# A change to a kernel

A Trainium2 kernel in raw Bass. Each change is traced through the code before it is run; then its result is given, and at the end why.

## The inputs

From the reference program:

~~~python
D_MODEL = 1024
BATCH = 1
SEQ = 256
DEPTH = 1
CHUNK = 64
N_META = 16
N_HEADS = 8
HEAD_DIM = 64
V_HEAD_DIM = 2 * HEAD_DIM
ATT_QK = N_HEADS * 2 * HEAD_DIM
ATT_V = N_HEADS * V_HEAD_DIM
CONV_CH = D_MODEL
CONV_K = 31
D_FF = 2816
FFN_CONV_K = 3
QB = 128
NEG_INF = -1e30
IN_COLS = 2 * ATT_QK + ATT_V + 2 * CONV_CH + 2 * D_MODEL
N_MEM = 256
EPS = 1e-6
NEG = -1e30
A_HEADS = 16
A_HEAD_DIM = 64
A_WIDTH = A_HEADS * A_HEAD_DIM
MOBA_BLOCK = 256
MOBA_TOPK = 3
MOBA_Q_CHUNK = 32
ROPE_THETA = 10000.0
B_HEADS = 8
B_KEY_DIM = 128
B_VAL_DIM = D_MODEL // B_HEADS
B_KEY_WIDTH = B_HEADS * B_KEY_DIM
B_VAL_WIDTH = B_HEADS * B_VAL_DIM
HGRN_CHUNK = 64
X_HEADS = 4
X_HEAD_DIM = D_MODEL // X_HEADS
FFN_HIDDEN = ((8 * D_MODEL + 3 * 256 - 1) // (3 * 256)) * 256
IN_WIDTHS = (A_WIDTH, A_WIDTH, A_WIDTH, B_KEY_WIDTH, B_KEY_WIDTH, B_VAL_WIDTH, B_VAL_WIDTH, D_MODEL, D_MODEL)
IN_WIDTH = A_WIDTH * 3 + B_KEY_WIDTH * 2 + B_VAL_WIDTH * 2 + D_MODEL * 2
def setup_inputs(seed=0):
    out = dict(first_inputs(seed))
    for name, value in second_inputs(seed + 1).items():
        if name != "x":
            out[name + "_2"] = value
    return out
def setup_inputs(seed=0):
    import zlib
    import numpy as np
    out = dict(_drawn_inputs(seed))
    spreads = {}
    factors = {'lambda_k1': 3.355,
     'lambda_q2': 3.542,
     'conv_dw_b': 3.691,
     'conv_ln_b': 6.857,
     'ffn_dw_b': 3.499,
     'norm_mix_g_2': 5.071,
     'hgrn_lb_logits_2': 3.103,
     'hgrn_norm_g_2': 8.0,
     'norm_x_g_2': 8.0,
     'norm_mem_g_2': 8.0,
     'norm_ffn_g_2': 16.42,
     'final_norm_g_2': 7.768}
    for name, (base, spread) in spreads.items():
        noise = np.random.default_rng([zlib.crc32(name.encode()), seed]).standard_normal(out[name].shape)
        drawn = base * np.exp(spread * noise) if base else spread * noise
        out[name] = __import__('jax').numpy.asarray(drawn.astype(out[name].dtype))
    for name, factor in factors.items():
        out[name] = (out[name] * factor).astype(out[name].dtype)
    return out
~~~

## The kernel

This version passes the check below. Parts that the changes do not touch are left out, as marked.

~~~python
from contextlib import ExitStack
import concourse.bass as bass
from concourse import mybir
F32 = mybir.dt.float32
F32R = mybir.dt.float32r
I32 = mybir.dt.int32
ALU = mybir.AluOpType
ACT = mybir.ActivationFunctionType
AX = mybir.AxisListType.X
P = 128
D = 1024
KB = D // P
SEQ = 256
# ... lines 14 to 17 left out
TQ = T1 - Q0
HEADS = 8
HD = 64
CHUNK = 64
TAPS = 31
# ... lines 23 to 45 left out
AT = {}
# ... lines 47 to 112 left out
    def bank(self, phase, t):
        return self.at[phase][7][t]
# ... lines 115 to 118 left out
STREAM = Stream()
CREDITED = ("tile_read", "bank_full", "bank_read", "probs_ready", "level_ready", "decay_ready", "conv_ready", "conv_added", "act_ready")
INPUTS = {"mix1": 0, "mem": 1, "mixed1": 2, "ffn1": 3, "mix2": 4, "oh": 5, "mixed2": 6, "cross": 7, "ffn2": 8}
# ... lines 122 to 138 left out
class Tally:
    def __init__(self, engine):
        self.engine, self.base, self.inside, self.i, self.body = engine, {}, {}, None, {}
    def before(self, sem, k=1):
        v = self.now(sem)
        (self.base if self.i is None else self.inside)[sem.name] = \
            (self.base if self.i is None else self.inside).get(sem.name, 0 if self.i is not None else credit(sem.name)) + k
        return v
    def next(self, sem, k=1):
        self.before(sem, k)
        return self.now(sem)
    def now(self, sem, but=0):
        v = self.base.get(sem.name, credit(sem.name)) - but
        if self.i is not None:
            v = self.i * self.body.get(sem.name, 0) + (v + self.inside.get(sem.name, 0))
        return v
# ... lines 155 to 164 left out
def hold(eng, sem, value):
    if not (isinstance(value, int) and value <= 0):
        eng.wait_ge(sem, value)
def blocks_kernel(nc, a):
    ctx = ExitStack()
    with ctx:
# ... lines 171 to 176 left out
        def sem(name):
            return ctx.enter_context(nc.semaphore(name))
# ... lines 179 to 182 left out
        xT = sb("xT", [P, KB, T1])
        sq = sb("sq", [P, KB, T1])
# ... lines 185 to 189 left out
        gates, att = branch[:, 0:2 * KB, :], branch[:, 2 * KB:3 * KB, :]
        act = sb("act", [P, FT, SEQ])
        work = sb("work", [P, 4864])
# ... lines 193 to 197 left out
        x_high = rounded("x_high", [P, KB, T1], "xT")
        x_low = rounded("x_low", [P, KB, TQ], "glu")
# ... lines 200 to 205 left out
        mixed_high = rounded("mixed_high", [P, KB, TQ], "act")
        ya_high = rounded("ya_high", [P, KB, SEQ], "branch", 2 * KB * TQ)
        ya_low = rounded("ya_low", [P, KB, SEQ], "conv")
        oh_high = rounded("oh_high", [P, KB, SEQ], "res")
        oh_low = rounded("oh_low", [P, KB, SEQ], "act", KB * SEQ)
# ... lines 211 to 214 left out
        ps = ctx.enter_context(nc.psum_tensor("ps", [P, 8, 512], F32))
        def carve(region, at, *shape):
            n = 1
            for d in shape:
                n *= d
            flat = region[:, at:at + n]
            if len(shape) == 1:
                return flat
            if len(shape) == 2:
                return flat.rearrange("p (a b) -> p a b", b=shape[1])
            return flat.rearrange("p (a b c) -> p a b c", b=shape[1], c=shape[2])
        def col(name, j=0, n=1):
            return table[:, AT[name] + j:AT[name] + j + n] if isinstance(j, int) else \
                table[:, bass.ds(j + AT[name], n)]
        ones, ident = col("ones", 0, P), col("ident", 0, P)
# ... lines 230 to 256 left out
        og = carve(actf, 0, KB, SEQ)
        oh = carve(actf, 2048, KB, SEQ)
# ... lines 259 to 261 left out
        k_r = carve(work, 512, 2, SEQ)
        rope_t = carve(work, 1024, 2, SEQ)
        vA = carve(work, 1536, 2, CW)
        iN = carve(work, 2048, 2, CW)
        p2 = carve(work, 2560, 3 * P)
        p2T = carve(work, 2944, 3 * P)
        tanh_q = carve(work, 3328, 2, SEQ)
        qh = carve(work, 3840, 2, SEQ)
# ... lines 270 to 275 left out
        ql = carve(sqf, 1024, len(LEVELS), P)
        kx = carve(sqf, 1920, P)
        amat = carve(actf, 4096, 3, P)
# ... lines 279 to 286 stand in the diff
        pX = carve(work, 0, 2, SEQ)
        pXT = carve(work, 512, 2, SEQ)
        nmax, rsum, rden, coef = (small[:, 2 * j:2 * j + 2] for j in range(4))
# ... lines 290 to 292 left out
        hgrn_g = small[:, 88:96]
# ... lines 294 to 300 left out
        tile_read = [sem(f"tile_read{b}") for b in range(4)]
        bank_full = {b: sem(f"bank_full{b}") for b in range(2, 9)}
        bank_read = {b: sem(f"bank_read{b}") for b in range(2, 8)}
        dve_step, act_step, pool_step = sem("dve_step"), sem("act_step"), sem("pool_step")
        consts_ready = sem("consts_ready")
        squared, rooted, normed = sem("squared"), sem("rooted"), sem("normed")
# ... lines 307 to 315 left out
        mixed = sem("mixed")
        tap0, gate_act = sem("tap0"), sem("gate_act")
        act_ready = [sem("act_ready0"), sem("act_ready1")]
        sigmoid_ready, forget_ready, log_ready, cum_ready, lb_exp = sem("sigmoid_ready"), sem("forget_ready"), sem("log_ready"), sem("cum_ready"), sem("lb_exp")
# ... lines 320 to 326 stand in the diff
        def spread(x, width):
            return x.rearrange("p (j o) -> p j o", o=1).to_broadcast([x.shape[0], x.shape[1], width])
        def splits_between(phase, then):
            return [(phase, 2, 2, 3), (phase, 3, 4, 5), (then, 0, 6, 7), (then, 1, 8, 8)]
        def low_half(eng, phase, i, c, half):
            slot, p = STREAM.at[phase][5][c % len(STREAM.at[phase][5])], STREAM.parity(phase, c)
            cols = slice(half * HALF_CHUNK, (half + 1) * HALF_CHUNK)
            eng.wait_ge(split_high, STREAM.split(phase, i, c) * 2 - half)
            eng.tensor_tensor(parts[:, LOW - HIGH + p, cols], ring[:, slot, cols], parts[:, p, cols].bitcast(F32), ALU.subtract)\
# ... lines 336 to 338 left out
        def _(sp):
# ... lines 340 to 344 left out
            def load(phase, i, c, free):
                first, _, _, _, _, slots, _, _ = STREAM.at[phase]
                for sem_, value in free:
                    sp.wait_ge(sem_, value)
                sp.dma_start(ring[:, slots[c], :], a["weights"][i * len(slots) + (first + c)]).then_inc(landed[slots[c]], 16)
# ... lines 350 to 372 left out
            for k in range(0, KB, 2):
                sp.wait_ge(normed, NORMS["out"] * KB + k + 2)
                sp.dma_start(a["out"][:, k:k + 2, :], xT[:, k:k + 2, 0:SEQ]).then_inc(out_sent, 16)
            sp.wait_ge(out_sent, 64)
# ... lines 377 to 386 stand in the diff
                    if ready is not None and t == 0:
                        pe.wait_ge(ready[0], ready[1] + k)
# ... lines 389 to 391 left out
            def by_token(phase, i, t, first, src, extra=None):
# ... lines 393 to 401 left out
                for k in range(KB):
                    mm = pe.matmul(ps[:, b, 0:CW], src(k, first, P), ring[:, slot, k * CW:(k + 1) * CW],
# ... lines 404 to 411 left out
            def norm_sum_of_two(width, which, src=sq, bank=4):
                hold(pe, rooted, n.before(rooted))
                hold(pe, bank_read[bank], n.now(bank_read[bank]))
                pe.wait_ge(summed, SUMS[which])
                pe.matmul(ps[:, bank, 0:width], ones, src[:, 0, 0:width], start=True, stop=False)
                pe.wait_ge(squared, n.next(squared, KB))
# ... lines 418 to 430 left out
            def token_sum_of_two(width, which):
                token_sums(((0, lambda: pe.wait_ge(summed, SUMS[which])),
                            (KB - 1, lambda: pe.wait_ge(squared, n.next(squared, KB)))), width)
# ... lines 434 to 479 left out
            def split_raw(phase, which, high_x, low_x, width):
                high, low = weight_parts(phase, 0)
                banks = [STREAM.bank(phase, e) for e in range(2)]
                def products(w, x, ks, ready=None, begin=False, end=False):
                    for k in ks:
                        if ready:
                            pe.wait_ge(ready, INPUTS[which] * KB + k + 1)
# ... lines 487 to 500 left out
                products(high, high_x, last, x_high_ready)
                products(low, high_x, last)
                products(high, low_x, last, x_low_ready, end=True)
            def split_late(phase, high_x, low_x, width, which, late):
                high, low = weight_parts(phase, 0)
                banks = [STREAM.bank(phase, e) for e in range(2)]
                def products(w, x, ks, begin=False, end=False):
                    for k in ks:
                        for e in range(2):
                            mm = pe.matmul(ps[:, banks[e], 0:width], w[:, k * CW + e * P:k * CW + e * P + P],
                                           x[:, k, 0:width], start=begin and k == 0, stop=end and k == KB - 1)
                            if end and k == KB - 1:
                                mm.then_inc(tile_done, 1)
                pe.wait_ge(split_high, STREAM.split(phase, 0, 0) * 2)
                for e in range(2):
# ... lines 516 to 521 stand in the diff
                products(high, low_x, range(KB - late))
                wait_low(phase, 0, 0)
# ... lines 524 to 530 stand in the diff
                    for k in range(KB):
                        if ready:
                            pe.wait_ge(ready, first + k + 1)
                        for e in es:
                            mm = pe.matmul(ps[:, banks[e], 0:width], w[:, k * CW + e * P:k * CW + e * P + P],
                                           x[:, k, first_token:first_token + width], start=begin and k == 0,
                                           stop=end and k == KB - 1)
                            if end and k == KB - 1:
                                mm.then_inc(tile_done, 1)
                if first is not None:
                    pe.wait_ge(split_high, STREAM.split(phase, i, c) * 2)
                    for e in range(2):
                        hold(pe, tile_read[banks[e]], STREAM.before(phase, i, 2 * c + e))
                    products((0, 1), high, x_high, begin=True, ready=x_high_ready)
                    wait_low(phase, i, c)
                    products((0, 1), low, x_high)
# ... lines 547 to 552 stand in the diff
            inverse_spread(5, T1)
            def scores1(u):
                h, i = u // 2, u % 2
# ... lines 556 to 577 left out
            def heads1(i, start=False):
                def proj(t):
# ... lines 580 to 585 left out
                    else:
                        pe.wait_ge(x_low_ready, 2 * KB)
# ... lines 588 to 644 left out
            def head_sums(src, width, ready, first=None):
                for b in range(4, 8):
                    hold(pe, bank_read[b], n.before(bank_read[b]))
                    pe.wait_ge(ready, n.next(ready) if first is None else first + b - 3)
                    pe.matmul(ps[:, b, 0:width], ones, src(b - 4), start=True, stop=True).then_inc(bank_full[b], 1)
# ... lines 650 to 670 left out
                tile("conv_out", 0, t, lambda k: conv[:, k, :], TQ, ready=(conv_act, 1))
            last_products = split_late("mix_out1", mixed_high, x_high, TQ, "mixed1", 1)
# ... lines 673 to 839 left out
                proj(15)
                n.leave(4)
            last_products = split_late("branch_a", ya_high, ya_low, SEQ, None, 2)
# ... lines 843 to 857 stand in the diff
            def scores_x(h):
                hold(pe, bank_read[4], n.before(bank_read[4]))
# ... lines 860 to 899 left out
            last_products = split_late("cross_out", ox_high, ox_low, SEQ, None, 2)
# ... lines 901 to 905 left out
            token_sums([(0, lambda: pe.wait_ge(summed, SUMS["last"])),
                        (6, lambda: pe.wait_ge(squared, n.next(squared, 7))),
                        (7, lambda: pe.wait_ge(squared, n.next(squared)))], SEQ)
            inverse_spread(4, SEQ)
        @block.scalar
        def _(sc):
            n = Tally("scalar")
            def act_fn(out, src, fn, sem_, **kw):
                ins = sc.activation(out, src, fn, **kw)
                ins.then_inc(sem_, 1)
                n.before(sem_)
                return ins
            def copy_tile(phase, i, t, out, src, scale=1.0, fn=ACT.Copy):
                b = STREAM.bank(phase, t)
                sc.wait_ge(tile_done, STREAM.done(phase, i, t))
                sc.activation(out, src, fn, scale=scale).then_inc(tile_read[b], 1)
            def root_of_mean(bank, width, count, eps, out, sem_):
                sc.wait_ge(bank_full[bank], n.next(bank_full[bank]))
                sc.activation(out, ps[:, bank, 0:width], ACT.Sqrt, bias=col(eps) if isinstance(eps, str) else eps,
                              scale=1.0 / count).then_inc(sem_, 1)
# ... lines 926 to 930 left out
            def high_parts(phase, i, c, free):
                slot, p = STREAM.at[phase][5][c % len(STREAM.at[phase][5])], STREAM.parity(phase, c)
                sc.wait_ge(landed[slot], STREAM.landed(phase, i, c))
                if free is not None:
                    sc.wait_ge(tile_done, free)
# ... lines 936 to 955 left out
            def exps1(u):
# ... lines 957 to 959 left out
                for m in range(2):
                    ins = sc.activation(ps[:, 4 + m, 0:width], ps[:, 4 + m, 0:width], ACT.Exp, bias=nmax[:, m:m + 1],
# ... lines 962 to 973 left out
            def heads1(i, start=False):
# ... lines 975 to 1007 left out
                sc.activation(vN[:, 1, :], ps[:, bk, 0:CW], ACT.Copy).then_inc(tile_read[bk], 1)
# ... lines 1009 to 1056 left out
            sc.activation(aMT[0:META, :, :], ps[0:META, 6, 0:LEAD * HEADS].rearrange("p (h q) -> p h q", q=LEAD),
                          ACT.Copy).then_inc(meta_T, 1)
            mem_v(4)
            sc.wait_ge(bank_full[7], n.next(bank_full[7]))
            sc.activation(att[:, :, 0:LEAD], ps[:, 7, 0:LEAD * HEADS].rearrange("p (h q) -> p h q", q=LEAD),
                          ACT.Copy).then_inc(bank_read[7], 1)
# ... lines 1063 to 1070 left out
            for j in range(4):
                root_of_mean(4 + j, TQ, P, "eps6", att_root[:, 0, j * TQ:(j + 1) * TQ], bank_read[4 + j])
            mem_v(5)
            root_of_mean(CONV_BANK, TQ, D, "eps5", root[:, 0:TQ], bank_read[CONV_BANK])
            for j in range(4):
                root_of_mean(4 + j, TQ, P, "eps6", att_root[:, 1, j * TQ:(j + 1) * TQ], bank_read[4 + j])
            mem_v(6)
            for k in range(KB):
# ... lines 1079 to 1081 left out
                sc.activation(conv[:, k, :], conv[:, k, :], ACT.Silu, scale=col("conv_ln_w", k),
                              bias=col("conv_ln_b", k)).then_inc(conv_act, 1)
            for t in range(KB):
                if t == 2:
                    high_parts("mix_out1", 0, 0, STREAM.done("mem_v", 0, 5))
# ... lines 1087 to 1093 stand in the diff
                    if d + 2 < 8:
                        high_parts(down, (d + 2) // 4, (d + 2) % 4, free[d])
                    else:
                        high_parts(down + "_end", 0, d + 2 - 8, free[d])
                    if between and d == 2:
                        between()
            def squares_of_sum(phase, src, then=None, raw=None, weight=None):
                load_table(ACT.Sqrt)
                for t in range(KB + 1):
# ... lines 1103 to 1105 left out
                    if t < KB:
                        b = STREAM.bank(phase, t)
                        sc.wait_ge(tile_read[b], STREAM.before(phase, 0, t) + 1)
                        act_fn(sq[:, t, 0:src(t).shape[-1]], src(t), ACT.Square, squared)
                        if raw is not None:
                            sc.activation(raw[:, t, 0:SEQ], src(t), ACT.Copy, scale=col(weight, t)).then_inc(x_high_ready, 1)
# ... lines 1112 to 1121 left out
            def ahead(phase, i, c, up):
                free = STREAM.done(phase, i, 2 * c + 1)
# ... lines 1124 to 1127 left out
            def ffn_taps(up, weights):
                def group(phase, i, j, g):
                    hold(sc, act_ready[g % 2], n.before(act_ready[g % 2], 2))
                    for e in range(4):
# ... lines 1132 to 1135 left out
                        act_fn(taps[:, 4 * (g % 2) + e, :], ps[:, bk, 0:SEQ], ACT.Identity, tap0,
                               scale=table[:, bass.ds(w * 3 + AT["ffn_dw_w"], 1)] if not isinstance(w, int) else col("ffn_dw_w", 3 * w),
                               bias=table[:, bass.ds(w + AT["ffn_dw_b"], 1)] if not isinstance(w, int) else col("ffn_dw_b", w))
# ... lines 1139 to 1207 left out
            def turned2():
                sc.wait_ge(bank_full[5], n.next(bank_full[5]))
                hold(sc, bank_full[8], n.now(bank_full[8]))
                sc.activation(p2T, ps[:, 5, 0:3 * P], ACT.Copy).then_inc(bank_read[5], 1)
                n.next(bank_full[8])
            def output2(i, s):
                sc.wait_ge(bank_full[8], n.now(bank_full[8]))
                sc.activation(ya_high[:, i * 2 + s, :], ps[:, VALUE_BANKS[s], 0:SEQ], ACT.Copy).then_inc(ya_rounded, 1)
            def hgrn_output(i, h):
                n.next(bank_full[3])
                sc.wait_ge(bank_full[3], n.next(bank_full[3]))
                sc.activation(oh[:, i * 2 + h, :], ps[:, 3, 0:SEQ], ACT.Copy).then_inc(bank_read[3], 1)
            sc.wait_ge(cum_ready, 2)
            with sc.Fori(0, 4) as i:
# ... lines 1222 to 1226 left out
                def tanh2(t, out, sem_):
                    sc.wait_ge(tile_done, STREAM.done("heads2", i, t))
                    sc.activation(out, ps[:, STREAM.bank("heads2", t), 0:SEQ], ACT.Tanh, scale=0.5).then_inc(sem_, 1)
# ... lines 1230 to 1273 left out
                copy2(12, gates[:, i * 2 + KB, 0:SEQ], fn=ACT.Tanh, scale=0.5)
# ... lines 1275 to 1277 left out
                copy2(13, gates[:, i * 2 + KB + 1, 0:SEQ], fn=ACT.Tanh, scale=0.5)
# ... lines 1279 to 1285 left out
                n.leave(4)
            load_table(ACT.Sqrt)
            sc.wait_ge(bank_read[3], 1 + 1 + 2 * HEADS)
# ... lines 1289 to 1304 stand in the diff
            high_parts("branch_b", 0, 1, STREAM.done("branch_a", 0, 7))
            for t in range(KB + 1):
                if t in (0, 2):
                    high_parts("branch_b", 0, t // 2 + 2, STREAM.done("branch_b", 0, t + 1))
                if t in (5, 8):
# ... lines 1310 to 1316 stand in the diff
                sc.wait_ge(max_ready, n.next(max_ready))
                for blk in range(2):
                    ins = sc.activation(pX[:, blk, :], ps[:, 4, blk * SEQ:(blk + 1) * SEQ], ACT.Exp,
                                        bias=nmax[:, blk:blk + 1], accum_out=rsum[:, blk:blk + 1])
                ins.then_inc(bank_read[4], 1)
            def turned_x(h):
                sc.wait_ge(bank_full[5], n.next(bank_full[5]))
                hold(sc, bank_full[6], n.now(bank_full[6]))
                sc.activation(pXT.rearrange("p a b -> p (a b)"), ps[:, 5, :], ACT.Copy).then_inc(bank_read[5], 1)
            def output_x(h):
                sc.wait_ge(bank_full[6], n.next(bank_full[6]))
                sc.activation(ox_high[:, 2 * h:2 * h + 2, :], ps[:, 6, :].rearrange("p (e t) -> p e t", t=SEQ), ACT.Copy)\
                  .then_inc(ox_rounded, 1)
# ... lines 1330 to 1368 left out
        def _(ve):
            n = Tally("vector")
            def step(ins):
                ins.then_inc(dve_step, 1)
                ve.wait_ge(dve_step, n.next(dve_step))
            def token_inverses(roots, columns):
                ve.wait_ge(token_rooted, roots)
                ve.reciprocal(token_root[:, 0:columns], token_root[:, 0:columns]).then_inc(token_inverse, 1)
# ... lines 1377 to 1384 left out
            def add_squares(which, src, width):
                for k in range(1, KB - 1):
                    ve.wait_ge(squared, SQUARES[which] * KB + k + 1)
                    ins = ve.tensor_tensor(src[:, 0, 0:width], src[:, 0, 0:width], src[:, k, 0:width], ALU.add)
                    if k < KB - 2:
                        step(ins)
                    else:
                        ins.then_inc(summed, 1)
# ... lines 1393 to 1442 left out
            def pair(j):
                return slice(j, j + 2) if isinstance(j, int) else bass.ds(j, 2)
            def conv_lead(j):
                w = col("conv_dw_w", j * TAPS, 2 * TAPS).rearrange("p (t k) -> p t k", k=TAPS)
                for l in range(LEAD):
                    ins = ve.tensor_tensor(lead_t[:, l, :, :], glu[:, pair(j), Q0 + l:Q0 + l + TAPS], w, ALU.mult)
                step(ins)
                step(ve.reduce_sum(lead_s, lead_t.rearrange("p l t k -> p t l k"), AX))
                bias = col("conv_dw_b", j, 2)
                step(ve.tensor_tensor(conv[:, pair(j), 0:LEAD], lead_s, spread(bias, LEAD), ALU.add))
            def conv_taps(j, first, end):
                for k in range(first, end):
                    for h in range(2):
# ... lines 1456 to 1463 left out
                        elif k < TAPS - 1:
                            ve.wait_ge(dve_step, n.now(dve_step, 1))
                            ve.scalar_tensor_tensor(acc, u, w, acc, ALU.mult, ALU.add).then_inc(dve_step, 1)
                            n.before(dve_step)
                        else:
                            ve.wait_ge(dve_step, n.now(dve_step, 1 - h))
# ... lines 1470 to 1519 left out
            ve.scalar_tensor_tensor(aM[0:LEAD, :, :], sM[0:LEAD, HEADS:, :], neg_lam[0:LEAD, :], sM[0:LEAD, 0:HEADS, :],
                                    ALU.mult, ALU.add).then_inc(meta_probs, 1)
# ... lines 1522 to 1524 left out
            for k in range(KB):
                ve.scalar_tensor_tensor(conv[:, k, :], ps[:, CONV_BANK, 0:TQ], -1.0 / D, conv[:, k, :], ALU.mult, ALU.add)\
                  .then_inc(centered, 1)
            add_squares("conv", xT, TQ)
            def gate_heads(g):
                heads = att[:, 4 * g:4 * g + 4, :].rearrange("p h t -> p (h t)")
                r_g = att_root[:, g, :]
                step(ve.reciprocal(r_g, r_g))
                step(ve.scalar_tensor_tensor(heads, heads, sub_w, r_g, ALU.mult, ALU.mult))
                ve.scalar_tensor_tensor(heads, gates[:, 4 * g:4 * g + 4, :].rearrange("p h t -> p (h t)"), 1.0, heads,
                                        ALU.add, ALU.mult).then_inc(att_gated, 1)
            n.next(bank_full[CONV_BANK])
            ve.wait_ge(bank_read[CONV_BANK], n.next(bank_read[CONV_BANK]))
            step(ve.reciprocal(rinv[:, 0:TQ], root[:, 0:TQ]))
# ... lines 1539 to 1547 stand in the diff
                if t == 2:
                    ve.wait_ge(bank_read[7], 1 + 4 * 4 + 1 + 2)
                    gate_heads(1)
# ... lines 1551 to 1560 stand in the diff
            def add_tiles(phase, dst, width, then=None, raw=None, low=None, weight=None, which=None):
                def low_raw(t):
                    ve.wait_ge(x_high_ready, INPUTS[which] * KB + t + 1)
                    ve.scalar_tensor_tensor(low[:, t, 0:SEQ], dst(t), col(weight, t), raw[:, t, 0:SEQ].bitcast(F32),
                                            ALU.mult, ALU.subtract).then_inc(x_low_ready, 1)
                for t in range(KB + 1):
                    if raw is not None and t == KB:
# ... lines 1568 to 1593 left out
            def tables1():
# ... lines 1595 to 1610 left out
                ve.tensor_tensor(lb_t[:, 8:16], l1, lb_t[:, 16:24], ALU.subtract).then_inc(consts_ready, 1)
# ... lines 1612 to 1623 left out
                step(ve.tensor_tensor(both_eps, col("eps6"), col("eps6"), ALU.mult))
                step(ve.tensor_scalar(both_col[:, :, 0], both_col[:, :, 0], col("eps6"), None, ALU.add))
# ... lines 1626 to 1686 left out
            def cumulate(i):
                for h in range(2):
                    for half in range(2):
                        part = bT[:, i * 2 + h, half * P:half * P + P]
                        ins = ve.tensor_tensor_scan(part, ones, part, 0.0, ALU.mult, ALU.add)
# ... lines 1692 to 1710 left out
            def place(l, bank, at, sem_):
                m = LEVELS[l]
                ve.sem_inc(place_waited, 1)
                ins = ve.copy_predicated(halves(diag, m)[:, :, 1, :], masks[:, l, :].rearrange("p (b m) -> p b m", m=m),
# ... lines 1715 to 1756 left out
            def silu2(i, t, x, tanh, out):
                b = STREAM.bank("heads2", t)
                ve.wait_ge(tanh_ready, n.next(tanh_ready))
                ve.scalar_tensor_tensor(out, tanh, 1.0, ps[:, b, 0:SEQ], ALU.add, ALU.mult).then_inc(tile_read[b], 1)
            def low_values(i, s):
                ve.wait_ge(ya_rounded, i * 2 + (s + 1))
                ve.tensor_tensor(ya_low[:, i * 2 + s, :], ps[:, VALUE_BANKS[s], 0:SEQ],
                                 ya_high[:, i * 2 + s, :].bitcast(F32), ALU.subtract).then_inc(bank_read[VALUE_BANKS[s]], 1)
# ... lines 1765 to 1770 left out
            def heads2(i, scan):
# ... lines 1772 to 1818 left out
                silu2(i, 14, 0, tanh_o[:, 0, :], og[:, i * 2, :])
                low_values(i, 1)
                silu2(i, 15, 0, tanh_o[:, 1, :], og[:, i * 2 + 1, :])
# ... lines 1822 to 1827 left out
            def gate_a(ts):
                for t in ts:
                    b = STREAM.bank("branch_a", t)
# ... lines 1831 to 1866 stand in the diff
                    ve.wait_ge(split_low[1], STREAM.split("branch_b", 0, 3))
                    low_v("mix_out2", 0, 0)
            low_mixed(7)
# ... lines 1870 to 1877 stand in the diff
                    ve.wait_ge(tile_done, STREAM.done("cross_q", 0, t))
                    ve.scalar_tensor_tensor(qX[:, t, :], ps[:, b, 0:SEQ], SEQ ** -0.5, rinv[:, 0:SEQ], ALU.mult, ALU.mult)\
                      .then_inc(tile_read[b], 1)
            def low_output(h):
                ve.wait_ge(ox_rounded, h + 1)
                ve.tensor_tensor(ox_low[:, 2 * h:2 * h + 2, :], ps[:, 6, :].rearrange("p (e t) -> p e t", t=SEQ),
                                 ox_high[:, 2 * h:2 * h + 2, :].bitcast(F32), ALU.subtract).then_inc(bank_read[6], 1)
# ... lines 1885 to 1932 left out
        def _(gp):
# ... lines 1934 to 1936 left out
            def add_squares(which, first, end, width, last=KB - 2):
                for k in range(first, end):
                    gp.wait_ge(squared, SQUARES[which] * KB + k + 1)
                    if k > 1:
                        gp.wait_ge(added, n.now(added))
                    ins = gp.tensor_tensor(sq[:, 0, 0:width], sq[:, 0, 0:width], sq[:, k, 0:width], ALU.add)
                    if k < last:
                        ins.then_inc(added, 1)
                        n.before(added)
                    else:
                        ins.then_inc(summed, 1)
            def hidden_parts(j):
                for x in range(2):
                    gp.tensor_copy(act_high[:, j + x, :], branch[:, j + x, 0:SEQ]).then_inc(hidden_high, 1)
                for x in range(2):
                    gp.wait_ge(hidden_high, n.next(hidden_high))
                    gp.sem_inc(diff_waited, 1)
# ... lines 1954 to 1988 left out
            def made1(phase, i, g):
                gp.wait_ge(act_ready[g], n.next(act_ready[g], 2))
            def made2(phase, i, g):
                for t in (4 * g + 2, 4 * g + 3):
                    gp.wait_ge(tile_read[STREAM.bank(phase, t)], STREAM.before(phase, i, t) + 1)
# ... lines 1994 to 1996 left out
            def add_conv(j):
                for x in range(2):
                    gp.wait_ge(conv_added, n.now(conv_added))
                    gp.tensor_tensor(rinv[:, 0:TQ], rinv[:, 0:TQ], conv[:, j + x, :], ALU.add).then_inc(conv_added, 1)
                    n.before(conv_added)
            gp.memset(rinv[:, 0:TQ], 0.0).then_inc(pool_step, 1)
            gp.wait_ge(pool_step, n.next(pool_step))
            for c in range(8):
                if c == 1:
                    gp.wait_ge(x_low_ready, KB)
                both("heads1", 0, c)
            with gp.Fori(0, 3) as i:
                n.enter("heads1", i)
                for c in range(8):
                    both("heads1", i + 1, c)
                    if c == 4:
                        gp.wait_ge(conv_ready, i * 2 + (1 + 2))
# ... lines 2014 to 2020 left out
            gp.wait_ge(final_ready, 1)
            for k in range(KB):
                gp.wait_ge(final_scaled, k + 1)
                gp.tensor_tensor(res2[:, k, :], res2[:, k, :], final_root, ALU.mult).then_inc(final_done, 1)
# ... lines 2025 to 2028 left out
            gp.wait_ge(cum_ready, 2)
            gp.memset(kl, 0.0).then_inc(pool_step, 1)
            gp.wait_ge(pool_step, n.next(pool_step))
            with gp.Fori(0, 4) as i:
                n.enter("heads2", i)
                gp.wait_ge(cum_ready, i * 2 + 2)
                for x in (0, 1, "low 2", 2, 3, "low 3", 4, 5, 6, "low 4", 7, 8, "low 5", 9, 10, "low 6", 11, 12, 13,
# ... lines 2036 to 2043 left out
                    hold(gp, decay_ready, n.now(decay_ready) - (x != 0))
                    n.before(decay_ready, 1 + (x % 7 == 6))
                    gp.sem_inc(diff_waited, 1)
                    gp.tensor_tensor(d[:, :, 0, :], middle, b[:, :, 0, :], ALU.subtract)
                    gp.tensor_tensor(d[:, :, 1, :], b[:, :, 1, :], middle, ALU.subtract).then_inc(diff_ready, 1)
                n.leave(4)
# ... lines 2050 to 2058 stand in the diff
            low_g("mix_out2", 0, 1)
            add_squares("cross", 1, 2, SEQ)
            low_g("mix_out2", 0, 2)
# ... lines 2062 to 2145 left out
~~~

## The check

Each version is built for the chip and then run in the instruction-level simulator with its race detector on. The run must end, and the outputs must be finite and agree with the reference within bounds. A version can fail by a data race, a semaphore race, a deadlock, NaN or inf, wrong values, a read of memory that it has not written, or a refusal by the build. The simulator fills memory that was never written with NaN and refuses most reads of bytes that still belong to an earlier tile.

## Change 1, to the kernel above

~~~diff
--- before.py
+++ after.py
@@ -279,8 +279,6 @@
         cos = carve(work, 4352, SEQ)
         sin = carve(work, 4608, SEQ)
         tanh_o = carve(actf, 4992, 2, SEQ)
-        branch_t = carve(work, 0, 2, SEQ)
-        head_root = carve(work, 512, 2, 4 * SEQ)
         rope_a, rope_b, rope_c = (carve(work, 3072 + SEQ * j, SEQ) for j in range(3))
         pos_i = rope_c.bitcast(I32)
         qX = carve(conv_f, 0, KB, SEQ)
@@ -320,7 +318,7 @@
         angle_ready, rope_ready = sem("angle_ready"), sem("rope_ready")
         diff_ready, decay_ready, level_ready, khs_ready = (sem(n) for n in ("diff_ready", "decay_ready", "level_ready", "khs_ready"))
         hgrn_ready, tanh_ready, roped = sem("hgrn_ready"), sem("tanh_ready"), sem("roped")
-        hgrn_scaled, hgrn_gated, ya_rounded, ox_rounded = sem("hgrn_scaled"), sem("hgrn_gated"), sem("ya_rounded"), sem("ox_rounded")
+        head_summed, head_rooted, ya_rounded, ox_rounded = sem("head_summed"), sem("head_rooted"), sem("ya_rounded"), sem("ox_rounded")
         split_high, split_low = sem("split_high"), [sem("split_low0"), sem("split_low1")]
         x_high_ready, x_low_ready, hidden_high, hidden_low = (sem(n) for n in ("x_high_ready", "x_low_ready", "hidden_high", "hidden_low"))
         place_waited, diff_waited = sem("place_waited"), sem("diff_waited")
@@ -377,10 +375,14 @@
         @block.tensor
         def _(pe):
             n = Tally("tensor")
+            def mixed_read(which, t):
+                if t >= 4:
+                    pe.wait_ge(x_low_ready, INPUTS[which] * KB + t - 3)
             def tile(phase, i, t, moving, width, ready=None):
                 b, c, e = STREAM.bank(phase, t), t // 2, t % 2
                 slot = STREAM.at[phase][5][c]
                 hold(pe, tile_read[b], STREAM.before(phase, i, t))
+                mixed_read("mixed1", t)
                 if e == 0:
                     pe.wait_ge(landed[slot], STREAM.landed(phase, i, c))
                 for k in range(KB):
@@ -516,6 +518,8 @@
                     hold(pe, tile_read[banks[e]], STREAM.before(phase, 0, e))
                 if which is not None:
                     pe.wait_ge(x_high_ready, INPUTS[which] * KB + KB - late)
+                if which == "mixed1":
+                    pe.wait_ge(x_low_ready, INPUTS[which] * KB + 6)
                 products(high, high_x, range(KB - late), begin=True)
                 if which is not None:
                     pe.wait_ge(x_low_ready, INPUTS[which] * KB + KB - late)
@@ -524,7 +528,7 @@
                 products(low, high_x, range(KB - late))
                 return lambda: (products(high, high_x, range(KB - late, KB)), products(low, high_x, range(KB - late, KB)),
                                 products(high, low_x, range(KB - late, KB), end=True))
-            def split_chunk(phase, i, c, width, first=None, x_low=x_low, x_high=x_high, first_token=0):
+            def split_chunk(phase, i, c, width, first=None, x_low=x_low, x_high=x_high, first_token=0, free=None):
                 high, low = weight_parts(phase, c)
                 banks = [STREAM.bank(phase, 2 * c + e) for e in range(2)]
                 def products(es, w, x, begin=False, end=False, ready=None):
@@ -547,6 +551,8 @@
                     products((0, 1), high, x_low, end=True, ready=x_low_ready)
                     return
                 for e in range(2):
+                    if free is not None:
+                        mixed_read(free, 2 * c + e)
                     split_tile(phase, i, 2 * c + e, x_high, x_low, width)
             pe.wait_ge(table_in, 16)
             token_sum_of_two(T1, "mix1")
@@ -843,15 +849,22 @@
             for b in VALUE_BANKS:
                 hold(pe, bank_read[b], n.now(bank_read[b]))
             last_products()
-            head_sums(lambda j: sq[:, j, 0:SEQ], SEQ, squared)
+            for h in range(HEADS):
+                b = 4 + h // 2
+                if h % 2 == 0:
+                    hold(pe, bank_read[b], n.now(bank_read[b]))
+                pe.wait_ge(squared, n.next(squared))
+                pe.matmul(ps[:, b, h % 2 * SEQ:(h % 2 + 1) * SEQ], ones, sq[:, h, 0:SEQ], start=True, stop=True)\
+                  .then_inc(head_summed, 1)
             hold(pe, bank_read[3], n.now(bank_read[3]))
             for c in range(1, 4):
                 split_chunk("branch_a", 0, c, SEQ, x_high=ya_high, x_low=ya_low)
-                if c == 1:
-                    head_sums(lambda j: sq[:, 4 + j, 0:SEQ], SEQ, squared)
-            split_chunk("branch_b", 0, 0, SEQ, first=INPUTS["oh"] * KB, x_high=oh_high, x_low=oh_low)
+            last_products = split_late("branch_b", oh_high, oh_low, SEQ, "oh", 2)
+            pe.wait_ge(x_low_ready, INPUTS["oh"] * KB + KB)
+            last_products()
             for c in range(1, 4):
-                split_chunk("branch_b", 0, c, SEQ, x_high=oh_high, x_low=oh_low)
+                split_chunk("branch_b", 0, c, SEQ, x_high=oh_high, x_low=oh_low, free="mixed2")
+            pe.wait_ge(x_low_ready, INPUTS["mixed2"] * KB + 6)
             split_chunk("mix_out2", 0, 0, SEQ, first=INPUTS["mixed2"] * KB)
             for c in range(1, 4):
                 split_chunk("mix_out2", 0, c, SEQ)
@@ -1087,7 +1100,7 @@
                 if t == 4:
                     high_parts("mix_out1", 0, 1, STREAM.done("mem_v", 0, 7))
                 sc.wait_ge(mixed, t + 1)
-                sc.activation(mixed_high[:, t, :], xT[:, t, 0:TQ], ACT.Copy).then_inc(x_high_ready, 1)
+                sc.activation(mixed_high[:, t, :], ps[:, STREAM.bank("conv_out", t), 0:TQ], ACT.Copy).then_inc(x_high_ready, 1)
             def down_high(down, between=None):
                 free = [STREAM.done(down, d // 4, d % 4) for d in range(8)] + [STREAM.done(down + "_end", 0, 0)]
                 for d in range(9):
@@ -1289,16 +1302,17 @@
             for h in range(HEADS):
                 act_fn(sq[:, h, 0:SEQ], oh[:, h, :], ACT.Square, squared)
             def head_roots(g):
-                for j in range(4):
-                    root_of_mean(4 + j, SEQ, P, "eps6", head_root[:, g, j * SEQ:(j + 1) * SEQ], bank_read[4 + j])
+                for b in range(4 + 2 * g, 6 + 2 * g):
+                    sc.wait_ge(head_summed, 2 * (b - 3))
+                    sc.activation(ps[:, b, :], ps[:, b, :], ACT.Sqrt, bias=col("eps6"), scale=1.0 / P).then_inc(head_rooted, 1)
             def round_heads(g):
-                for h in range(4 * g, 4 * g + 4):
-                    sc.wait_ge((hgrn_gated, hgrn_ready)[g], h % 4 + 1)
-                    sc.activation(oh_high[:, h, :], oh[:, h, :], ACT.Copy).then_inc(x_high_ready, 1)
+                for pair in (2 * g, 2 * g + 1):
+                    sc.wait_ge(hgrn_ready, 2 * pair + 2)
+                    sc.activation(oh_high[:, 2 * pair:2 * pair + 2, :].rearrange("p h t -> p (h t)"), ps[:, 4 + pair, :], ACT.Copy)                      .then_inc(x_high_ready, 2)
             head_roots(0)
+            head_roots(1)
             high_parts("branch_a", 0, 2, STREAM.done("branch_a", 0, 1))
             high_parts("branch_a", 0, 3, STREAM.done("branch_a", 0, 3))
-            head_roots(1)
             round_heads(0)
             high_parts("branch_b", 0, 0, STREAM.done("branch_a", 0, 5))
             round_heads(1)
@@ -1310,7 +1324,8 @@
                     high_parts("mix_out2", 0, t // 8, STREAM.done("branch_b", 0, 5 + t // 8 * 2))
                 if t < KB:
                     sc.wait_ge(mixed, KB + t + 1)
-                    sc.activation(x_high[:, t, 0:SEQ], sq[:, t, 0:SEQ], ACT.Copy).then_inc(x_high_ready, 1)
+                    sc.activation(x_high[:, t, 0:SEQ], ps[:, STREAM.bank("branch_b", t), 0:SEQ], ACT.Copy)\
+                      .then_inc(x_high_ready, 1)
             squares_of_sum("mix_out2", lambda t: res2[:, t, :], "cross_q", cross_high, "norm_x_g_2")
             root_of_mean(4, SEQ, D, "eps6", root[:, 0:SEQ], rooted)
             def exps_x(h):
@@ -1539,9 +1554,9 @@
             for k in range(KB):
                 ve.tensor_tensor(conv[:, k, :], conv[:, k, :], rinv[:, 0:TQ], ALU.mult).then_inc(conv_scaled, 1)
             def low_mixed1(t):
+                z = ps[:, STREAM.bank("conv_out", t), 0:TQ]
                 ve.wait_ge(x_high_ready, INPUTS["mixed1"] * KB + t + 1)
-                ve.tensor_tensor(x_high[:, t, 0:TQ], xT[:, t, 0:TQ], mixed_high[:, t, :].bitcast(F32), ALU.subtract)\
-                  .then_inc(x_low_ready, 1)
+                ve.tensor_tensor(x_high[:, t, 0:TQ], z, mixed_high[:, t, :].bitcast(F32), ALU.subtract).then_inc(x_low_ready, 1)
             ve.wait_ge(bank_read[7], 1 + 4 * 4 + 1 + 1)
             gate_heads(0)
             for t in range(KB):
@@ -1551,10 +1566,10 @@
                 ve.wait_ge(att_gated, t // 4 + 1)
                 b = STREAM.bank("conv_out", t)
                 ve.wait_ge(tile_done, STREAM.done("conv_out", 0, t))
-                ve.scalar_tensor_tensor(xT[:, t, 0:TQ], gates[:, KB + t, :], 1.0, ps[:, b, 0:TQ], ALU.add, ALU.mult)\
-                  .then_inc(tile_read[b], 1)
+                z = ps[:, b, 0:TQ]
+                ve.scalar_tensor_tensor(z, gates[:, KB + t, :], 1.0, z, ALU.add, ALU.mult).then_inc(tile_read[b], 1)
                 ve.wait_ge(tile_read[b], STREAM.before("conv_out", 0, t) + 1)
-                ve.tensor_tensor(xT[:, t, 0:TQ], xT[:, t, 0:TQ], att[:, t, :], ALU.add).then_inc(mixed, 1)
+                ve.tensor_tensor(z, z, att[:, t, :], ALU.add).then_inc(mixed, 1)
                 if t >= 1:
                     low_mixed1(t - 1)
             low_mixed1(KB - 1)
@@ -1831,36 +1846,46 @@
                     ve.wait_ge(tile_done, STREAM.done("branch_a", 0, t))
                     ve.scalar_tensor_tensor(xT[:, t, 0:SEQ], gates[:, t, 0:SEQ], 1.0, ps[:, b, 0:SEQ], ALU.add, ALU.mult)\
                       .then_inc(tile_read[b], 1)
+            def head_at(h):
+                return ps[:, 4 + h // 2, h % 2 * SEQ:(h % 2 + 1) * SEQ]
+            def gate_b(pair):
+                ve.wait_ge(head_rooted, pair + 1)
+                step(ve.reciprocal(ps[:, 4 + pair, :], ps[:, 4 + pair, :]))
+                for h in (2 * pair, 2 * pair + 1):
+                    ins = ve.scalar_tensor_tensor(head_at(h), oh[:, h, :], hgrn_g[:, h:h + 1], head_at(h), ALU.mult, ALU.mult)
+                    if h % 2:
+                        step(ins)
+                for h in (2 * pair, 2 * pair + 1):
+                    ve.tensor_tensor(head_at(h), head_at(h), og[:, h, :], ALU.mult).then_inc(hgrn_ready, 1)
+            def low_b(pair):
+                heads = slice(2 * pair, 2 * pair + 2)
+                ve.wait_ge(x_high_ready, INPUTS["oh"] * KB + 2 * pair + 2)
+                ve.tensor_tensor(oh_low[:, heads, :].rearrange("p h t -> p (h t)"), ps[:, 4 + pair, :],
+                                 oh_high[:, heads, :].rearrange("p h t -> p (h t)").bitcast(F32), ALU.subtract)                  .then_inc(x_low_ready, 2)
             gate_a(range(2))
-            for g in range(2):
-                ve.wait_ge(bank_read[7], n.next(bank_read[7]))
-                step(ve.reciprocal(head_root[:, g, :], head_root[:, g, :]))
-                gate_a(range(2 + 2 * g, 4 + 2 * g))
-                for j in range(4):
-                    h = 4 * g + j
-                    ins = ve.scalar_tensor_tensor(oh[:, h, :], oh[:, h, :], hgrn_g[:, h:h + 1],
-                                                  head_root[:, g, j * SEQ:(j + 1) * SEQ], ALU.mult, ALU.mult)
-                    if g == 0:
-                        ins.then_inc(hgrn_scaled, 1)
-                    else:
-                        step(ins)
-                        ve.tensor_tensor(oh[:, h, :], oh[:, h, :], og[:, h, :], ALU.mult).then_inc(hgrn_ready, 1)
-            for h in range(HEADS):
-                ve.wait_ge(x_high_ready, INPUTS["oh"] * KB + h + 1)
-                ve.tensor_tensor(oh_low[:, h, :], oh[:, h, :], oh_high[:, h, :].bitcast(F32), ALU.subtract)\
-                  .then_inc(x_low_ready, 1)
-            gate_a(range(6, 8))
+            gate_b(0)
+            gate_b(1)
+            gate_a(range(2, 4))
+            gate_b(2)
+            low_b(0)
+            low_b(1)
+            gate_a(range(4, 6))
+            gate_b(3)
+            low_b(2)
+            gate_a((6,))
+            low_b(3)
+            gate_a((7,))
             def low_mixed(t):
                 ve.wait_ge(x_high_ready, INPUTS["mixed2"] * KB + t + 1)
-                ve.tensor_tensor(x_low[:, t, 0:SEQ], sq[:, t, 0:SEQ], x_high[:, t, 0:SEQ].bitcast(F32), ALU.subtract)\
-                  .then_inc(x_low_ready, 1)
+                z = ps[:, STREAM.bank("branch_b", t), 0:SEQ]
+                ve.tensor_tensor(x_low[:, t, 0:SEQ], z, x_high[:, t, 0:SEQ].bitcast(F32), ALU.subtract).then_inc(x_low_ready, 1)
             for t in range(KB):
                 b = STREAM.bank("branch_b", t)
                 ve.wait_ge(tile_done, STREAM.done("branch_b", 0, t))
-                ve.scalar_tensor_tensor(branch_t[:, t % 2, :], gates[:, KB + t, 0:SEQ], 1.0, ps[:, b, 0:SEQ], ALU.add, ALU.mult)\
-                  .then_inc(tile_read[b], 1)
+                z = ps[:, b, 0:SEQ]
+                ve.scalar_tensor_tensor(z, gates[:, KB + t, 0:SEQ], 1.0, z, ALU.add, ALU.mult).then_inc(tile_read[b], 1)
                 ve.wait_ge(tile_read[b], STREAM.before("branch_b", 0, t) + 1)
-                ve.tensor_tensor(sq[:, t, 0:SEQ], xT[:, t, 0:SEQ], branch_t[:, t % 2, :], ALU.add).then_inc(mixed, 1)
+                ve.tensor_tensor(z, z, xT[:, t, 0:SEQ], ALU.add).then_inc(mixed, 1)
                 if t >= 1:
                     low_mixed(t - 1)
                 if t == 7:
@@ -1870,8 +1895,7 @@
             low_v("mix_out2", 0, 1)
             add_tiles("mix_out2", lambda t: res2[:, t, :], SEQ, "cross_q", cross_high, cross_low, "norm_x_g_2", "cross")
             inverse_root(SEQ, 2)
-            n.next(bank_full[4], 3)
-            n.next(bank_read[4], 2)
+            n.next(bank_full[4])
             def query_x(h):
                 for t in (2 * h, 2 * h + 1):
                     b = STREAM.bank("cross_q", t)
@@ -2050,9 +2074,6 @@
             gp.wait_ge(split_low[1], STREAM.split("heads2", 3, 9))
             both("branch_a", 0, 2)
             both("branch_a", 0, 3)
-            for h in range(4):
-                gp.wait_ge(hgrn_scaled, h + 1)
-                gp.tensor_tensor(oh[:, h, :], oh[:, h, :], og[:, h, :], ALU.mult).then_inc(hgrn_gated, 1)
             for c in range(4):
                 both("branch_b", 0, c)
             low_g("mix_out2", 0, 0)
~~~

### Trace

**Step 1. Hunks in order.**
- SBUF names: `branch_t` and `head_root` (region `work`) go.
- Semaphores: `hgrn_scaled` and `hgrn_gated` go; `head_summed` and `head_rooted` come.
- PE: `mixed_read` is added and called in `tile`; `split_late` gains a "mixed1" wait; `split_chunk` gains `free`.
- PE: head sums become eight half-bank matmuls in banks 4–7; branch_b's first chunk becomes `split_late`; mix_out2 gains a wait.
- ACT: `mixed_high` is copied from PSUM; roots run in place; `round_heads` copies head pairs with +2; `x_high` is copied from PSUM.
- DVE: mixed1 and mixed2 sums stay in PSUM; `gate_b` and `low_b` are new; the tally corrections on bank 4 shrink.
- Pool: the multiplication of `oh` by `og` goes.

**Step 2. Is a conv_out bank overwritten while its sum still lives there?**
`tile_read[b]` now fires before the sum is complete. The later readers are ACT's `mixed_high` copy and DVE's `low_mixed1`. The latter waits for `x_high_ready` 16+t+1 and then increments `x_low_ready` to 16+t+1.

PE tile 4 waits for 17, which is low(0); tile 7 waits for 20, which is low(3). That matches four rotating banks, the number of `tile_read` semaphores. The printed lines do not list conv_out's banks. mix_out1 waits for 22, low(5), before its tiles 0 and 1 reuse the banks of tiles 4 and 5. Its `last_products` include k=7 of the low operand, so tiles 2 and 3 come after low(7); the wait just before them is left out.

**Step 3. Can those waits form a cycle?**
Low(0) is issued after DVE's t=1, which needs tile 1 only. Low(3) comes after t=4, which needs tile 4, issued before tile 7. On ACT, x_high(3) stands before the t=4 `high_parts` wait, and the t=2 wait for mem_v tile 5 comes after `mem_v(6)` on that queue. No cycle.

`tile` hard-codes "mixed1"; an earlier phase calling it with t≥4 would hang. The only printed call is conv_out; lines 650–670 are partly left out.

**Step 4. Does the missing xT write matter?**
`x_high` aliases `xT` with equal shape. `low_mixed1` writes it from `z` and `mixed_high`, so nothing reads an old sum from `xT`. The convolution squares in `xT` were consumed before `root`, hence before `conv_act` and conv_out.

In mixed2, DVE reads `xT[:, t]`, increments `mixed`, and ACT overwrites the alias only after `mixed` reaches 8+t+1. That closes the write-after-read.

**Step 5. Operand rules.**
`scalar_tensor_tensor(z, gates, 1.0, z)`, `tensor_tensor(z, z, att)`, the `head_at` operations and `low_b` each have one PSUM tensor input, and every PSUM output is four bytes wide. The Trainium skill's PSUM page says a second PSUM input on VectorE reads as zeros; none occurs. ACT may read and write PSUM, as in-place `exps1` does. A pair is 2×256 = 512 fp32, exactly one 2 KiB bank.

**Step 6. Head sums.**
Bank 4 takes heads 0 and 1 in columns 0–255 and 256–511. The second `start=True` clears the whole bank's bits. The Trainium skill states that bits, not data, are cleared; both are one-matmul groups, so neither is added to later.

ACT waits for `head_summed` 2, 4, 6, 8 for banks 4–7, so PE has finished each bank. `head_rooted` 1..4 releases DVE bank by bank. DVE on bank 4 and ACT on bank 5 do not collide.

**Step 7. `gate_b` inside DVE.**
The reciprocal is stepped. The two scaled products are followed by one step on the odd one; VectorE is strict FIFO, and `conv_lead` likewise steps only its last instruction before reading all of them. Then `hgrn_ready` rises by 2 per pair: ACT's waits are 2, 4, 6, 8. Its copies raise `x_high_ready` to 42, 44, 46, 48, and `low_b` waits for those same values.

Is +2 on a compute increment legal? The Trainium skill's overview says compute semaphores go by 1, while `then_inc` takes a count. No printed line of the kernel before the change shows a compute +2, so this remains a build risk, though no printed builder check refuses it.

**Step 8. Aliases of `oh`.**
`oh` is `actf` 2048–4095 and `oh_low` is `act` from `KB*SEQ` = 2048: the same bytes. `low_b(0)` overwrites heads 0–1 after `gate_b(0)` read them, through `hgrn_ready` and ACT's `x_high_ready`. `gate_b(3)` later reads heads 6–7, untouched until `low_b(3)`. ACT's squares of `oh` precede the sums and roots. `og` is DVE-written; its `tile_read` increments are waited for by later PE tiles that gate_a waits on before the last `og` reads, and `head_rooted` also stands between.

**Step 9. Run branch_a by hand.**
PE: chunk 0, eight sums, chunk 1. DVE: `gate_a` 0,1, then pairs 0,1, then tiles 2,3. ACT: roots, then branch_a parts 2 (tile 1 done) and 3 (tile 3 done), then rounding pairs 0,1. Tiles 4,5 use banks released by `gate_a(range(2))`; `low_b(0)` and `low_b(1)` need only ACT work reachable after tile 3.

ACT next waits for tile 5, which PE can finish. DVE reads tiles 4,5, gates pair 3, and waits for pair 2's rounding, which follows tile 5. Tile 6, `low_b(3)` and tile 7 close the sequence. Pool has no dependence on the removed semaphores. No cycle.

**Step 10. branch_b and mix_out2.**
`split_late` waits for 46 on both operands, then 48 before the last products. Begin falls on k=0; end and `tile_done` on k=7. Wait 48 also proves banks 4–7 were released by `low_b`.

Tiles 4–7 wait for 49–52, low(0)–low(3). ACT's t=2 wait needs only tile 3, and t=5 needs tile 5, which needs low(1). mix_out2 waits for 54, low(5); its first chunk consumes all eight lows before tiles 2 and 3.

**Step 11. Tallies.**
The old sums added two to `bank_full[4..7]` and two to `bank_read[4..7]`. PE now uses `n.now` without advancing, ACT no longer counts them, and DVE drops both `bank_read[7]` counts, two of three on `bank_full[4]`, and two on `bank_read[4]`. The remaining one is the cross norm. `squared` still advances eight on PE. The counts agree.

**Step 12. Weighing.**
No failure follows from the printed lines. The riskiest new access is keeping sums in rotating PSUM banks after `tile_read` fires; `mixed_read` with the 22 and 54 waits closes it. Remaining doubt lies in the +2 increment, unseen calls of `tile`, and the unseen bank lists. The forecast is that the version passes.

Verdict before the run: it passes the check (chance of passing: 79 in 100).

### Result

The version passed the check. It also gave the right result on a Trainium2 chip.

## Why change 1 passed

A near version failed with a data race:

~~~text
PsumBankConflict: PSUM bank conflict (core 0): Activation READ(ps) and the earlier DVE WRITE(ps) both use PSUM bank 4, partitions 0-31, and nothing orders them: the earlier instruction is DVE instruction #1131 and engine Activation is only synchronized with DVE instructions through #1130.
Prior Instruction I-11363 : DVE TensorTensor out=[dt.float32@ps_set+2304:[[4096, 128], [1, 256]]] in=[dt.float32@ps_set+2304:[[4096, 128], [1, 256]], dt.float32@act_set+256:[[5632, 128], [1, 256]]] op=AluOpType.mult  update:S[hgrn_ready]++1
[cut]
~~~

From that version to this one:

~~~diff
--- before.py
+++ after.py
@@ -1307,8 +1307,7 @@
                     sc.activation(ps[:, b, :], ps[:, b, :], ACT.Sqrt, bias=col("eps6"), scale=1.0 / P).then_inc(head_rooted, 1)
             def round_heads(g):
-                for h in range(4 * g, 4 * g + 4):
-                    sc.wait_ge(hgrn_ready, h + 1)
-                    sc.activation(oh_high[:, h, :], ps[:, 4 + h // 2, h % 2 * SEQ:(h % 2 + 1) * SEQ], ACT.Copy)\
-                      .then_inc(x_high_ready, 1)
+                for pair in (2 * g, 2 * g + 1):
+                    sc.wait_ge(hgrn_ready, 2 * pair + 2)
+                    sc.activation(oh_high[:, 2 * pair:2 * pair + 2, :].rearrange("p h t -> p (h t)"), ps[:, 4 + pair, :], ACT.Copy)                      .then_inc(x_high_ready, 2)
             head_roots(0)
             head_roots(1)
@@ -1859,9 +1858,9 @@
                 for h in (2 * pair, 2 * pair + 1):
                     ve.tensor_tensor(head_at(h), head_at(h), og[:, h, :], ALU.mult).then_inc(hgrn_ready, 1)
-            def low_b(heads):
-                for h in heads:
-                    ve.wait_ge(x_high_ready, INPUTS["oh"] * KB + h + 1)
-                    ve.tensor_tensor(oh_low[:, h, :], head_at(h), oh_high[:, h, :].bitcast(F32), ALU.subtract)\
-                      .then_inc(x_low_ready, 1)
+            def low_b(pair):
+                heads = slice(2 * pair, 2 * pair + 2)
+                ve.wait_ge(x_high_ready, INPUTS["oh"] * KB + 2 * pair + 2)
+                ve.tensor_tensor(oh_low[:, heads, :].rearrange("p h t -> p (h t)"), ps[:, 4 + pair, :],
+                                 oh_high[:, heads, :].rearrange("p h t -> p (h t)").bitcast(F32), ALU.subtract)                  .then_inc(x_low_ready, 2)
             gate_a(range(2))
             gate_b(0)
@@ -1869,9 +1868,12 @@
             gate_a(range(2, 4))
             gate_b(2)
-            low_b(range(4))
+            low_b(0)
+            low_b(1)
             gate_a(range(4, 6))
             gate_b(3)
-            low_b(range(4, 8))
-            gate_a(range(6, 8))
+            low_b(2)
+            gate_a((6,))
+            low_b(3)
+            gate_a((7,))
             def low_mixed(t):
                 ve.wait_ge(x_high_ready, INPUTS["mixed2"] * KB + t + 1)
~~~

The easiest place to break is the rounding of head pairs out of PSUM. `head_at` puts heads 2p and 2p+1 in bank 4+p, and `gate_b` finishes them with two DVE multiplies, each raising `hgrn_ready` by 1. ACT waits `2 * pair + 2`, so both writes to the bank are over before its one copy reads it. `low_b` then waits for `x_high_ready` at 42, 44, 46 or 48, after that whole copy.

The deciding rule is the Trainium skill's PSUM page: two engines must not touch one bank × quadrant at once, even in disjoint columns.

The near version waited `h + 1`. The message names DVE #1131, an in-place multiply at `ps_set+2304`; 2304 = 4×512 + 256, so head 1 in bank 4. ACT was synchronized only through #1130. The printed part does not give the ACT operand, but the code leaves only head 0's copy, released by `hgrn_ready` 1: head 1's copy waits for 2, which #1131 itself raises. The columns are disjoint, the bank is shared. The near `low_b`, waiting per head, could also read head 0 while ACT copies head 1; that pair was not run to a report. The per-pair wait and the per-pair `low_b` remove both.

The trace in hindsight. The forecast was right. Step 7 decided it: `hgrn_ready` waits 2, 4, 6, 8 and `x_high_ready` 42, 44, 46, 48 recount correctly. It never asked whether ACT and DVE could meet in one bank through different heads, which is the risk the near version shows. Step 12 named the rotating sums instead. The result settles the `+2` increment doubted in step 7: the build accepted it. Steps 2 and 3 rested on left-out lines for conv_out's banks and other calls of `tile`; the pass shows no hang or conflict there.

To carry over. When two heads share a PSUM bank and pass between ACT and DVE, check that each wait covers the other engine's last access to the whole bank, not only to the columns being read.
